# A change to a kernel

A Trainium2 kernel in Tile. Each change is traced through the code before it is run; then its result is given, and at the end why.

## The inputs

From the reference program:

~~~python
D_MODEL = 1024
BATCH = 1
SEQ = 512
DEPTH = 2
CHUNK = 64
N_MIXERS = 2
N_LAYERS_A = (DEPTH + 1) // 2
N_LAYERS_B = DEPTH // 2
A_HEADS = 8
A_HEAD_DIM = 64
A_V_DIM = 2 * A_HEAD_DIM
Q_BLOCK = 128
T5_BUCKETS = 32
T5_MAX_DIST = 1024
B_HEADS = 16
B_HEAD_DIM = D_MODEL // B_HEADS
LEFT_CHUNKS = 8
BAND = (LEFT_CHUNKS + 1) * CHUNK
MAX_REL = 256
N_EXPERTS = 16
N_GROUPS = 4
E_PER_GROUP = N_EXPERTS // N_GROUPS
TOPK_GROUPS = 1
TOP_K = 2
D_FF_EXPERT = 512
NORM_EPS = 1e-6
NEG_INF = -1e30
kernel_name = "hybrid_diffattn_chunkattn_grouped_moe"
_drawn_inputs = setup_inputs
def setup_inputs(seed: int = 0) -> dict:
    key = jax.random.key(seed)
    ks = jax.random.split(key, 24)
    D, F, E = D_MODEL, D_FF_EXPERT, N_EXPERTS
    nrm = lambda k, shape, s: jax.random.normal(k, shape, jnp.float32) * s
    gain = lambda k, shape: 1.0 + 0.02 * jax.random.normal(k, shape, jnp.float32)
    return {
        "x": nrm(ks[0], (BATCH, SEQ, D), 1.0),
        "c": nrm(ks[1], (BATCH, D), 1.0),
        "ada_w": nrm(ks[2], (DEPTH, D, 6 * D), 0.5 * D ** -0.5),
        "ada_b": nrm(ks[3], (DEPTH, 6 * D), 0.01),
        "norm_mix_g": gain(ks[4], (DEPTH, D)),
        "norm_ffn_g": gain(ks[5], (DEPTH, D)),
        "t5_bias": nrm(ks[6], (T5_BUCKETS, A_HEADS), 0.2),
        "a_w_qkv": nrm(ks[7], (N_LAYERS_A, D, 3 * D), D ** -0.5),
        "a_q_gain": gain(ks[8], (N_LAYERS_A, A_HEAD_DIM)),
        "a_k_gain": gain(ks[9], (N_LAYERS_A, A_HEAD_DIM)),
        "a_lambda": nrm(ks[10], (N_LAYERS_A, 4, A_HEAD_DIM), 0.1),
        "a_subln_g": gain(ks[11], (N_LAYERS_A, A_V_DIM)),
        "a_w_o": nrm(ks[12], (N_LAYERS_A, D, D), D ** -0.5),
        "b_w_qkv": nrm(ks[13], (N_LAYERS_B, D, 3 * D), D ** -0.5),
        "b_q_gain": gain(ks[14], (N_LAYERS_B, B_HEAD_DIM)),
        "b_k_gain": gain(ks[15], (N_LAYERS_B, B_HEAD_DIM)),
        "b_rel_bias": nrm(ks[16], (N_LAYERS_B, B_HEADS, 2 * MAX_REL + 1), 0.2),
        "b_w_o": nrm(ks[17], (N_LAYERS_B, D, D), D ** -0.5),
        "router_w": nrm(ks[18], (D, E), D ** -0.5),
        "router_bias": nrm(ks[19], (E,), 0.01),
        "moe_w_gate": nrm(ks[20], (DEPTH, E, D, F), D ** -0.5),
        "moe_w_up": nrm(ks[21], (DEPTH, E, D, F), D ** -0.5),
        "moe_w_down": nrm(ks[22], (DEPTH, E, F, D), F ** -0.5),
    }
def setup_inputs(seed=0):
    import zlib
    import numpy as np
    out = dict(_drawn_inputs(seed))
    spreads = {}
    factors = {'norm_mix_g': 4.612,
     'a_q_gain': 7.605,
     'a_k_gain': 5.93,
     'a_subln_g': 3.519,
     'b_q_gain': 8.0,
     'b_k_gain': 8.0,
     'b_rel_bias': 4.97}
    for name, (base, spread) in spreads.items():
        noise = np.random.default_rng([zlib.crc32(name.encode()), seed]).standard_normal(out[name].shape)
        drawn = base * np.exp(spread * noise) if base else spread * noise
        out[name] = __import__('jax').numpy.asarray(drawn.astype(out[name].dtype))
    for name, factor in factors.items():
        out[name] = (out[name] * factor).astype(out[name].dtype)
    return out
~~~

## The kernel

This version passes the check below. Parts that the changes do not touch are left out, as marked.

~~~python
import math
from contextlib import ExitStack
from itertools import islice
import numpy as np
import concourse.bass as bass
import concourse.tile as tile
from concourse import mybir
from concourse._compat import with_exitstack
F32 = mybir.dt.float32
F32R = mybir.dt.float32r
BF = mybir.dt.bfloat16
F16 = mybir.dt.float16
I32 = mybir.dt.int32
AF = mybir.ActivationFunctionType
OP = mybir.AluOpType
AX = mybir.AxisListType
PSUM = bass.MemoryType.PSUM
DRAM = bass.MemoryType.DRAM
D = 1024
S = 512
NT = S // 128
NE = 16
FF = 512
EPS = 1e-6
# ... lines 25 to 31 stand in the diff
class Ring:
    def __init__(self, nc, pool, tag, bufs):
        self.nc, self.pool, self.tag, self.bufs = nc, pool, tag, bufs
        self.todo, self.ready, self.live = [], [], []
    def add(self, items):
        self.todo.extend(items)
        self.pump()
    def pump(self):
        while len(self.live) < self.bufs and self.todo:
            ap = self.todo[0]
# ... lines 42 to 45 left out
            self.todo.pop(0)
# ... lines 47 to 52 left out
    def take(self):
        return self.ready.pop(0)
    def done(self, t):
        for v in self.live:
            if v[0] is t:
                v[1] = True
        while self.live and self.live[0][1]:
            self.live.pop(0)
        self.pump()
def run_streams(streams):
    live = [[g, float(tot), 0.0] for g, tot in streams]
# ... lines 64 to 78 left out
):
    nc = tc.nc
    V, A, P, G = nc.vector, nc.scalar, nc.tensor, nc.gpsimd
    ctx.enter_context(tc.manual_schedule())
    const = ctx.enter_context(tc.tile_pool(name="const", bufs=1))
    small = ctx.enter_context(tc.tile_pool(name="small", bufs=3))
    dram = ctx.enter_context(tc.tile_pool(name="dram", bufs=1, space=DRAM))
    ringp = ctx.enter_context(tc.tile_pool(name="ring", bufs=1))
    psum = ctx.enter_context(tc.tile_pool(name="psum", bufs=1, space=PSUM))
    def bank(tag, bufs):
        return psum.tile([128, 512], F32, tag=tag, name=tag, bufs=bufs)
    def bc_row(ap, off, n):
        return bass.AP(tensor=ap.tensor, offset=ap.offset + off, ap=[[0, 128], [1, n]])
    def col(ap, off, p, n=1):
        return bass.AP(tensor=ap.tensor, offset=ap.offset + off, ap=[[n, p], [1, n]])
    def flip(b):
        v = b.rearrange("p (t i) -> p t i", i=128)
        return bass.AP(tensor=v.tensor, offset=v.offset + 127, ap=[list(v.ap[0]), list(v.ap[1]), [-1, 128]])
    bg, fin_bg = [], []
    def bg_step(n=1, q=None):
        for _ in range(n):
            v = q if q is not None else fin_bg or bg
            if v:
                v.pop(0)()
    def rsqrt1(s0, s1, out, eng=V):
# ... lines 104 to 121 left out
        G.tensor_scalar(m, src, scale, eps, op0=OP.mult, op1=OP.add)
        G.tensor_scalar(y.bitcast(I32), m.bitcast(I32), -0.5, float(0x5F3759DF), op0=OP.mult, op1=OP.add)
        for _ in range(3):
# ... lines 125 to 129 left out
    def rsqrt(n, src, scale, eps, later=None, out=None):
# ... lines 131 to 148 left out
    xs = const.tile([128, NT, D], F32)
# ... lines 150 to 153 left out
    A.activation(cth, ccol, AF.Exp, scale=-1.0)
    V.tensor_scalar(cth, cth, 1.0, None, op0=OP.add)
    V.reciprocal(cth, cth)
    V.tensor_mul(csil, ccol, cth)
    R_A = 3
    ring = Ring(nc, ringp, "ring", R_A)
    def ada_item(l, g, j):
        return [bass.AP(tensor=ada_w.tensor, offset=ada_w.offset + (l * D + j) * 6 * D + g * 2048,
                        ap=[[8 * 6 * D, 128], [2048, 1], [1, 2048]])]
    def ada_item0(h, i):
        return [bass.AP(tensor=ada_w.tensor, offset=ada_w.offset + j * 6 * D + h * 512,
                        ap=[[8 * 6 * D, 128], [D, 2], [1, 512]]) for j in (2 * i, 2 * i + 1)]
    def qkv_item(w, blk, q):
# ... lines 167 to 174 stand in the diff
    BLOCKS += [("wo", 0, q) for q in range(4)]
    ADA_SEQ = [(0, 1), (0, 2), (1, 0), (1, 1), (1, 2)]
    def w_at(l, n):
        return (1, 0)[l] if 1 <= n <= 11 else 0
    ada_list = [(l, g, j) for l, g in ADA_SEQ for j in range(8)]
    ada_after = ([0, 4, 4, 4, 4, 4, 3, 3, 2, 2, 2, 0, 0, 0, 0, 0], [0, 0, 1, 1, 1, 1, 1, 2, 1, 0, 0, 0, 0, 0, 0, 0])
    ADA_ENG = dict(zip(ADA_SEQ, [(), (0, 1, 3, 4, 6, 7), (0, 2, 4, 6), (0, 3, 6), (0, 1, 3, 4, 6, 7)]))
    def w_item(l, b):
        kind, i, q = b
        if kind == "qkv":
# ... lines 185 to 187 left out
    def mixer_items(l):
        items = []
        for n in range(len(BLOCKS)):
            new = [ada_item(*al.pop(0)) for _ in range(ada_after[l][n])]
# ... lines 192 to 195 left out
    ring.add([ada_item0(0, i) for i in range(4)] + [w_item(0, BLOCKS[0])] + [ada_item0(1, i) for i in range(4)]
             + mixer_items(0))
# ... lines 198 to 204 left out
        for nb in range(2):
            square(t, nb, bank("s", 2))
    jp = const.tile([128, 128], I32)
    G.iota(jp, pattern=[[1, 128]], base=0, channel_multiplier=-1)
    ident = const.tile([128, 128], F32)
    V.tensor_scalar(ident, jp, 0.0, None, op0=OP.is_equal)
    before = const.tile([128, 128], F16)
    V.tensor_scalar(before, jp, 0.0, None, op0=OP.is_gt)
# ... lines 213 to 217 left out
    G.iota(slot1, pattern=[[1, 128]], base=1, channel_multiplier=0,
           allow_small_or_imprecise_dtypes=True)
# ... lines 220 to 229 left out
    G.iota(seq, pattern=[[1, NE]], base=0, channel_multiplier=0, allow_small_or_imprecise_dtypes=True)
# ... lines 231 to 254 left out
    def gains(rws, lamb, lpr):
        V.tensor_copy(rw[:, :, :NE], rws)
        V.scalar_tensor_tensor(gain, qg[:, :, 0:1], 0.125, qg[:, :, 1:2], op0=OP.mult, op1=OP.mult)
        V.tensor_scalar(subg, subg, 1.0 - lambda_init, None, op0=OP.mult)
# ... lines 259 to 261 left out
        A.activation(lam2[:, 2:4], lam2[:, 0:2], AF.Exp)
        V.tensor_sub(nlam, lam2[:, 3:4], lam2[:, 2:3])
        V.tensor_scalar(nlam, nlam, -lambda_init, None, op0=OP.add)
    modd = dram.tile([2, 6 * D], F32, name="modd")
    rowsA = dram.tile([8, RELW], F32, name="rowsA")
    rowsB = dram.tile([16, RELW], F32, name="rowsB")
    wsp = ctx.enter_context(tc.tile_pool(name="wsp", bufs=4))
    def split_half(raw, k, scale=None, eng=V, later=None):
        s = slice(1024 * k, 1024 * k + 1024)
# ... lines 271 to 277 stand in the diff
        else:
            later.append(lambda: eng.tensor_sub(lo, raw[:, s], hi.bitcast(F32)))
        return hi, lo
    mod_ps, adap = {}, []
    mcol = const.tile([128, 2, 4, 8], F32)
    pe_bg = []
    def cols(l, mr, at):
        cb = bank("tr", 2)
        for j in range(4):
            P.transpose(cb[:, 128 * j:128 * j + 128], mr[:, j:512:4], ident)
        for i, h, q in at:
            s = slice(4 * h, 4 * h + 4)
            if i % 2:
                V.scalar_tensor_tensor(mcol[:, l, i, s], cb[:, 32 * q:512:128], 1.0, (gmix if i == 1 else gffn)[:, l, s],
                                       op0=OP.add, op1=OP.mult)
            else:
                V.tensor_copy(mcol[:, l, i, s], cb[:, 32 * q:512:128])
    def ada_start(l, g):
        if 1 not in mod_ps and l:
            b = adap[1].tile([128, NT, 256], F32, tag="g1", name="adab", bufs=1)
            mod_ps[1] = b[:, 0:2, :].rearrange("p a b -> p (a b)")
            G.memset(mod_ps[1], 0.0)
        if 1 not in mod_ps:
            mod_ps[1] = adap[0].tile([128, 512], F32, name="adab")
            mod_ps[2] = adap[0].tile([128, 512], F32, tag="p", name="moda", bufs=4)
            for b in mod_ps.values():
                V.memset(b, 0.0)
# ... lines 305 to 310 stand in the diff
    def ada_first(h, i):
        raw = ring.take()
        t = raw.rearrange("p (j n w) -> p j n w", j=2, n=2)
        if 0 not in mod_ps:
            mod_ps[0] = bank("ada", 1)
        o = [mod_ps[0][64 * h + 32 * n:64 * h + 32 * n + 32, :] for n in range(2)]
        for j in range(2):
            for n in range(2):
                P.matmul(o[n], csil[:, 2 * i + j:2 * i + j + 1].to_broadcast([128, 32]), t[:, j, n, :],
                         start=(i == 0 and j == 0), stop=(i == 3 and j == 1))
            for n in range(2 if i == 3 and j == 0 else 0):
                q = 64 * n + 32 * h
                P.matmul(o[n], ones_f[q:q + 1, :].to_broadcast([1, 32]), mod_ps[1][q:q + 1, :],
                         start=False, stop=False)
        ring.done(raw)
        if i == 3:
            s = slice(64 * h, 64 * h + 64)
# ... lines 328 to 332 left out
    def ada_sum(l, g, v, w, last):
        first = 0 not in mod_ps
        if first:
            mod_ps[0] = bank("ada", 1)
        for n in range(4):
            wn = w[:, 512 * n:512 * n + 512] if v is not ones_f else w[n // 2][:, 512 * (n % 2):512 * (n % 2) + 512]
            P.matmul(mod_ps[0][32 * n:32 * n + 32, :], v.to_broadcast([128, 32]), wn, start=first, stop=last)
        if last:
            ada_end(l, g)
    def ada_next(l, g, j, acc):
        if ada_tot:
            ada_tot.pop()()
        t = ring.take()
        ej = ADA_ENG[l, g]
        if j == 4:
            ada_start(l, g)
        if j not in ej:
            ada_sum(l, g, csil[:, j:j + 1], t, j == 7)
            ring.done(t)
            return
# ... lines 353 to 367 stand in the diff
        ada_tot.append(lambda: ada_sum(l, g, ones_f, acc, j == 7))
    ada_tot = []
    def ada_end(l, g):
# ... lines 371 to 376 stand in the diff
            pe_bg.append(lambda: G.dma_start(
                bass.AP(tensor=modd.tensor, offset=modd.offset + l * 6 * D + g * 2048 + n * 512,
                        ap=[[512, 2], [1, 512]]), mr[32 * n:32 * n + 64:32, :]))
    def keep_busy(n):
        b = bank("s", 2)
        for t in range(n):
            P.matmul(b, ident, xs[:, t % NT, 0:512], start=True, stop=True)
    first_low = []
    def first_parts():
        raw = ring.take()
        parts = [split_half(raw, k, later=first_low) for k in range(2)]
        first_low.append(lambda: ring.done(raw))
        return parts
    def mixer(l, on_half, on_x, before_tail, tail_side, first):
        stk, st = ExitStack(), ExitStack()
        attk = stk.enter_context(tc.tile_pool(name="attk", bufs=1))
        att = st.enter_context(tc.tile_pool(name="att", bufs=1))
# ... lines 394 to 398 left out
        htp = hst.enter_context(tc.tile_pool(name="htp", bufs=1, side="right"))
# ... lines 400 to 412 left out
        if l == 0:
            v0, v1 = (att.tile([128, NT * 256], F32, tag="v", name="v", bufs=2) for _ in range(2))
            oh, t5s = v0[0:32, 0:RELW], v0[0:32, RELW:RELW + 8]
            ra, rbt = v1[0:8, 0:RELW], v1[32:48, 0:RELW]
            rws = v1[:, RELW:RELW + 8 * NE].rearrange("p (j e) -> p j e", e=NE)
# ... lines 418 to 421 left out
            raw = ring.take()
            first = [split_half(raw, 0, eng=V)]
            cols_first(0)
        state = {}
        def load_split(i):
            raws, parts = [], []
            def piece(k):
# ... lines 429 to 438 stand in the diff
        cur = first
        state["cur"] = load_split(1)
        acc = [bank("mm", 2), bank("mm", 2), bank("s", 2), bank("s", 2)]
        raw0 = att.tile([128, NT, 256], F32, tag="g1", name="raw0", bufs=1)
        def acc_j(j):
            wh, wl = cur[j // 4]
            w = slice(256 * (j % 4), 256 * (j % 4) + 256)
            for t in range(NT):
                for i, (a, b) in enumerate(((hT_hi, wh), (hT_lo, wh), (hT_hi, wl))):
                    P.matmul(acc[t][:, :256], a[:, j, 128 * t:128 * t + 128], b[:, w],
                             start=(j == 0 and i == 0), stop=(j == 7 and i == 2))
        def turn_j(j):
            b = bank("o", 1) if j in (2, 5) else bank("tr", 2)
            for t in range(NT):
                P.transpose(b[:, 128 * t:128 * t + 128], xn[t][:, 512 * (j // 4) + j % 4:512 * (j // 4) + 512:4], ident)
# ... lines 454 to 478 left out
        for v in steps_:
# ... lines 480 to 485 left out
            elif v >= 10:
# ... lines 487 to 489 left out
        for t in range(NT):
            A.activation(raw0[:, t, :], acc[t][:, :256], AF.Copy)
        if l == 0:
            gains(rws, lamb, lpr)
            for o, n in ((0, 512), (512, 128)):
                b = bank("o", 1)
                P.matmul(b[0:8, :n], t5s, oh[:, o:o + n], start=True, stop=True)
                V.tensor_copy(ra[:, o:o + n], b[0:8, :n])
            G.dma_start(rowsA, ra)
            V.tensor_copy(rbt[:, 0:256], rbt[:, 256:257].to_broadcast([16, 256]))
            G.dma_start(rowsB, rbt)
        qkvT = {}
        def o_tiles(q, dt=F32R):
            return [attk.tile([128, 2, S], dt, tag=f"o{h}{q % 3}", name=f"o{h}{q % 3}") for h in range(2)]
        ada_acc = [t.rearrange("p a b -> p (a b)") for t in o_tiles(2, F32)]
        Tt = {}
        oT = {}
        def load_T(p):
            if p > 7:
                return
            n = 1 if l == 0 else 2
            rows = rowsA if l == 0 else rowsB
            for i in range(n):
                t = att.tile([128, 512], F32, tag="T", name="T", bufs=2 + 2 * l)
                G.memset(t[64:128, 448:512], NEG)
                o = rows.offset + (n * p + i) * RELW + 1
                G.dma_start(t[0:64, :], bass.AP(tensor=rows.tensor, offset=o, ap=[[1, 64], [1, 512]]))
                G.dma_start(t[64:128, 0:448], bass.AP(tensor=rows.tensor, offset=o + 64, ap=[[1, 64], [1, 448]]))
                Tt[p, i] = t
        def post_qk(i, q, raw):
            sq = htp.tile([128, NT, 256], F32, tag="big", name="big", bufs=4)
            A.activation(sq, raw, AF.Square)
            ss = small.tile([128, 16], F32, tag="ss", name="ss")
            bg.extend([lambda: None] * 9)
            bg.append(lambda: V.tensor_reduce(ss, sq.rearrange("p t (h d) -> p (t h) d", d=64),
                                              axis=AX.X, op=OP.add))
            r = rsqrt(16, ss, 1.0 / 64, EPS, later=bg)
# ... lines 527 to 545 stand in the diff
            def tick():
                nonlocal n_y
                n_y += 1
                bg_step(3)
                if pe_bg and n_y in (3, 6, 9):
                    pe_bg.pop(0)()
                if side and n_y >= slots_[-len(side)] and n_y in slots_:
                    side.pop(0)()
            if kind == "qkv":
                raw = (att if i == 2 else htp).tile([128, NT, 256], F32, tag="v" if i == 2 else "big", name="raw",
                                                    bufs=2 if i == 2 else 4)
            for t in range(NT):
                ts_ = slice(128 * t, 128 * t + 128)
                if kind == "qkv":
                    ps = bank("mm", 2)
                    k = 0
                    for j in range(8):
                        hi, lo = parts[j // 4]
                        w = slice(256 * (j % 4), 256 * (j % 4) + 256)
                        for a, b in ((hT_hi, hi), (hT_lo, hi), (hT_hi, lo)):
                            P.matmul(ps[:, :256], a[:, j, ts_], b[:, w], start=(k == 0), stop=(k == 23))
                            k += 1
                            if k == 24:
                                A.activation(raw[:, t, :], ps[:, :256], AF.Copy)
                            if k % 8 == 0:
                                tick()
                                yield 870.0
                else:
                    ohi, olo = oT[q]
                    for nb in range(2):
# ... lines 576 to 585 stand in the diff
                            on_half(t, nb, ps)
                            bg_step(5)
                        tick()
                        yield 1300.0
                        if q == 3:
                            on_x(t, nb)
            while side:
                side.pop(0)()
            while pe_bg and kind == "wo":
                pe_bg.pop(0)()
            state["cur"] = nxt
            if kind == "wo":
                if q == 3:
                    on_x(NT, 0)
            elif i == 2:
                qkvT[q, 2] = raw
            else:
                post_qk(i, q, raw)
        def flush_post():
# ... lines 605 to 607 left out
            i, q, raw = state.pop("post")
            tiles = []
            for pr in range(2):
                hi, lo = (att.tile([128, S], F32R, tag=f"{'qk'[i]}T{n}", name=f"{'qk'[i]}T{n}", bufs=3 - i)
# ... lines 612 to 630 left out
        def att_stream(q):
            v = qkvT[q, 2]
            ohi, olo = oT[q] = o_tiles(q)
            ob = {}
            def scores(pr, qt):
# ... lines 636 to 646 left out
                for m in range(2):
                    T = Tt[2 * q + pr, 0 if l == 0 else m]
                    p = att.tile([128, 512], F32, tag="p", name="p", bufs=4)
                    V.tensor_tensor_reduce(out=p[:, :nk], in0=pst[m][:, :nk], in1=T[:, 512 - nk:],
                                           scale=-1.0, scalar=3e38, op0=OP.add, op1=OP.min,
# ... lines 652 to 702 left out
            def finish_a(pr):
# ... lines 704 to 706 left out
                on = att.tile([128, 4, 128], F32, tag="on", name="on", bufs=1)
# ... lines 708 to 714 left out
                for t in range(NT):
                    fin_bg.append(lambda t=t: V.scalar_tensor_tensor(
                        on[:, t, :], on[:, t, :], r4[:, t:t + 1], subg, op0=OP.mult, op1=OP.mult))
                return on
            def parts_o(ohi, olo, pr, b):
                oh_ = ohi[:, pr, :].rearrange("p (t i) -> p t i", i=128)
                A.activation(oh_, flip(b), AF.Copy)
                V.tensor_sub(olo[:, pr, :].rearrange("p (t i) -> p t i", i=128), flip(b), oh_.bitcast(F32))
            def finish_b(ohi, olo, pr, on):
                if on is None:
                    return
                bg_step(len(fin_bg), fin_bg)
                b = bank("tr", 2)
                for t in range(NT):
                    P.transpose(b[:, 128 * t:128 * t + 128], on[:, t, :], ident)
                parts_o(ohi, olo, pr, b)
            state["finish_b"] = finish_b
            steps = [(pr, qt) for pr in range(2) for qt in range(NT)]
            scored, turned_, fin = {}, {}, state.pop("fin", None)
            wait = 3
            for i in range(len(steps) + 3):
                if i - 1 in scored:
                    pr, qt, pl, st_ = scored[i - 1]
                    scored[i - 1] = pr, qt, weigh(pr, qt, pl, st_)
                if fin:
                    wait -= 1
                    if wait == 0:
                        finish_b(*fin)
                        fin = None
                if i - 3 in turned_:
                    pr, qt, pT = turned_.pop(i - 3)
                    values(pr, qt, pT)
                    if qt == NT - 1:
                        fin, wait = (ohi, olo, pr, finish_a(pr)), 3
                if i - 2 in scored:
                    pr, qt, pl = scored.pop(i - 2)
# ... lines 751 to 755 left out
                    scored[i] = scores(pr, qt)
                yield 1.0
            state["fin"] = fin
        def att_cost():
            return 11.0
        idx = {b: n for n, b in enumerate(BLOCKS)}
# ... lines 762 to 781 stand in the diff
            run_streams(streams)
            for _ in main:
                pass
            flush_post()
            if n == 4:
                state["finish_b"](*state.pop("fin"))
            if n == 3:
                hst.close()
                before_tail()
        st.close()
# ... lines 792 to 798 stand in the diff
        return 1 if u and u not in TWO else 0
    def weights_items(l, ids, expert):
        def src(w, v):
            return w[l, v:v + 1] if v < NS else w[l, bass.ds(expert(v), 1)]
        def gu(w, v, h):
            return lambda: (v < NS or "t" in ids) and [src(w, v).rearrange("o (h p j) f -> p (o h) j f", p=128, j=4)[:, h]]
        def dn(v, h):
            return lambda: (v < NS or "t" in ids) and [src(moe_w_down, v).rearrange("o (p h d) f -> p (o h) d f", p=128, h=2)[:, h]]
        it = []
        for u in range(NU + 1):
            up, down = [], []
            if u < NU:
                k = "raw" if u in TWO else "gu"
                up = [(k, gu(w, v, h)) for w in (moe_w_gate, moe_w_up) for h in range(2) for v in UNITS[u]]
            if u:
                down = [("gu" if h < n_split(u - 1) else "dn", dn(v, h)) for h in range(2) for v in UNITS[u - 1]]
# ... lines 815 to 818 left out
    first = None
    for l in range(2):
        tp, mst, rst = (ExitStack() for _ in range(3))
        hs = dram.tile([S, D], F32, name=f"hs{l}")
        xb = dram.tile([S, D], F32, name=f"xb{l}")
        srw = small.tile([128, NE], F32, tag="srw", name="srw", bufs=2)
        rstd = small.tile([128, NT], F32, tag="rstd", name="rstd", bufs=2)
        T = {}
        def before_tail():
            T["ring"] = Ring(nc, mst.enter_context(tc.tile_pool(name="mring", bufs=1, side="right")), "mring", R_M)
            T["ss"] = small.tile([128, NT, 2], F32, tag="ssx", name="ssx")
            ring.add([a for _, a, w in items if w == 0])
            T["ring"].add([a for _, a, w in items if w == 1])
            if l == 0:
                ring.add([w_item(1, BLOCKS[0])] + mixer_items(1))
        split_q, down_q, open_ = [], [], []
        ids, rows_of = {}, {}
        def expert(v):
            if v not in rows_of:
                rows_of[v] = nc.values_load(ids["t"][0:1, v:v + 1], engines=[mybir.EngineType.SP], min_val=0, max_val=NE - 1)
            return rows_of[v]
        items = weights_items(l, ids, expert)
        pieces = list(items)
        def ring_of(w):
            return (ring, T["ring"], T.get("ring2"))[w]
        def pass_on():
            while pieces and pieces[0][0] == "dn":
                r = ring_of(pieces.pop(0)[2])
                down_q.append((r, r.take()))
        def split_next(eng=V, later=None):
            if open_:
                r, raw = open_.pop()
                split_q.append(split_half(raw, 1, eng=eng, later=later))
                if later is None:
                    r.done(raw)
                else:
                    later.append(lambda: r.done(raw))
                return
            pass_on()
            if pieces and pieces[0][0] == "gu":
                r = ring_of(pieces.pop(0)[2])
                raw = r.take()
                split_q.append(split_half(raw, 0, eng=eng, later=later))
                open_.append((r, raw))
        def raw_next():
            pass_on()
            k, _, w = pieces.pop(0)
# ... lines 866 to 868 left out
        def on_start():
            p = T["p"]
            T["rwa"] = p.tile([128, 8, 32], F32, name="rwa")
# ... lines 872 to 876 left out
        def on_half(t, nb, ps):
            A.activation(ps, xs[:, t, 512 * nb:512 * nb + 512], AF.Square, accum_out=T["ss"][:, t, nb:nb + 1])
        def on_cols(t, k):
            if k == 0:
                T["hT"] = T["p"].tile([128, 8, 128], F32, name="hTr", tag="hTr", bufs=1)
# ... lines 882 to 908 left out
        def on_x(t, nb):
            if t + nb == 0:
                on_start()
            elif nb:
# ... lines 913 to 915 left out
                T["keep"] = lambda: nc.sync.dma_start(xb[128 * t:128 * t + 128, :], xs[:, t, :])
                if t < NT - 1:
                    T.pop("keep")()
            elif t:
                on_cols(t - 1, 1)
                on_row(t - 1)
            if t == NT:
                on_router(NT - 1)
# ... lines 924 to 930 stand in the diff
        for _ in tail:
            pass
        lgb = bank("tr", 2)
        P.transpose(lgb[:, 0:128], T["lsb"], ident)
        keep_busy(5)
        sc = small.tile([128, NT, NE], F32, tag="sc", name="sc", bufs=1)
        E4 = [128, NT, NE]
        V.tensor_tensor(sc, lgb[:, 0:128].rearrange("p (t e) -> p t e", e=32)[:, :, :NE],
                        rstd[:, :, None].to_broadcast(E4), op=OP.mult)
        V.tensor_tensor(sc, sc, srw[:, None, :].to_broadcast(E4), op=OP.add)
        A.activation(sc, sc, AF.Exp, scale=-1.0)
        bg_step(len(late), late)
        tp.close()
        ast.close()
        rt = mst.enter_context(tc.tile_pool(name="route", bufs=1))
        g2 = rt.tile([128, D], F32, name="g2")
        sst = ExitStack()
        tmp = sst.enter_context(tc.tile_pool(name="tmp", bufs=1))
        V.tensor_scalar(sc, sc, 1.0, None, op0=OP.add)
# ... lines 950 to 982 left out
        V.tensor_scalar(top, rk, 2.0, None, op0=OP.is_lt)
# ... lines 984 to 995 left out
        idx = rt.tile([128, NU], I32, name="idx")
# ... lines 997 to 1019 left out
        def slots(u, i=True, w=True):
# ... lines 1021 to 1051 left out
        def scatter(ix, y, n=128):
            G.indirect_dma_start(out=xb, out_offset=bass.IndirectOffsetOnAxis(ap=ix[0:n], axis=0), in_=y[0:n],
                                 in_offset=None, bounds_check=S - 1, oob_is_err=False, compute_op=OP.add)
        slot_rows(0)
        slots(0, w=False)
        gather(0)
        sst.close()
        mp = mst.enter_context(tc.tile_pool(name="moe", bufs=1))
        b2 = bank("tr", 2)
        for t in range(NT):
            P.matmul(b2[:, 0:NE], ones_b, Mb[:, t, :], start=(t == 0), stop=(t == NT - 1))
        cnt = rt.tile([128, NE], F32, name="cnt")
        key = rt.tile([128, NE], F32, name="key")
        perm = rt.tile([128, NR, NR], F32, name="perm")
        place = rt.tile([128, NR], F32, name="place")
        less = rt.tile([128, NE], F32, name="less")
        flag = rt.tile([1, 1], I32, name="flag")
        gw = rt.tile(E4, F32, name="gw")
        gsum = rt.tile([128, NT], F32, name="gsum")
        def moved(src, n):
            s = mp.tile([128, n, NR, NR], F32, tag="y", name="moved", bufs=2)
            sh = [128, n, NR, NR]
            V.tensor_tensor(s, src[:, :, None, :].to_broadcast(sh), perm[:, None, :, :].to_broadcast(sh), op=OP.mult)
            V.tensor_reduce(src, s, axis=AX.X, op=OP.add)
        def places():
            V.tensor_copy(cnt, b2[:, 0:NE])
            V.scalar_tensor_tensor(key, cnt, -float(NE), seq, op0=OP.mult, op1=OP.add)
            sh = [128, NR, NR]
            k = key[:, NS:]
            V.tensor_tensor(perm, k[:, None, :].to_broadcast(sh), k[:, :, None].to_broadcast(sh), op=OP.is_lt)
            V.tensor_reduce(place, perm, axis=AX.X, op=OP.add)
            V.memset(less[:, 0:NS], 0.0)
            V.tensor_scalar(less[:, NS:], place, NL - 0.5, 64.0, op0=OP.is_gt, op1=OP.mult)
# ... lines 1085 to 1087 left out
        def order_experts():
            sh = [128, NR, NR]
            V.tensor_tensor(perm, seq[:, 0:NR, None].to_broadcast(sh), place[:, None, :].to_broadcast(sh), op=OP.is_equal)
# ... lines 1091 to 1119 left out
        def t_row(b, i, f):
            A.activation(f, b[:, 128 * (i % 4):128 * (i % 4) + 128], AF.Identity,
                         scale=mcol[:, l, 3, i:i + 1], bias=mcol[:, l, 2, i:i + 1])
        def t_parts(src, step=4):
            hi = mp.tile([128, 8, 128], F32R, tag="hgTh", name="hgTh")
            lo = mp.tile([128, 8, 128], F32R, tag="hgTl", name="hgTl")
# ... lines 1126 to 1182 left out
        def act2(t, u, pool):
            V.scalar_tensor_tensor(t, t, 0.5, u, op0=OP.mult, op1=OP.mult)
            return t
        def evac_y(w, banks, y):
            for nb in range(2):
                s = slice(512 * nb, 512 * nb + 512)
                V.scalar_tensor_tensor(y[:, s], banks[nb], w, g2[:, s], op0=OP.mult, op1=OP.mult)
            return y
        def overflow():
            cv = nc.values_load(flag[0:1, 0:1], min_val=-128, max_val=S)
            with tc.If(cv > 0):
                with tc.tile_pool(name="ovf", bufs=1) as op_:
                    gate_weights()
                    pe4 = op_.tile([128, NT], F32, name="pe4")
                    rm = op_.tile([128, 1], F32, name="rm")
                    ax4 = op_.tile([128, NT, 5], BF, name="ax4")
                    ixo = op_.tile([128, 1], I32, name="ixo")
                    wso = op_.tile([128, 1], F32, name="wso")
                    oho = mp.tile([128, NT, 128], BF, tag="heTh", name="oho")
                    hgo = mp.tile([128, D], F32, tag="y", name="hgo", bufs=2)
                    yo = mp.tile([128, D], F32, tag="hgTl", name="yo")
                    hTo = yo.rearrange("p (j i) -> p j i", i=128)
                    wbuf = [mp.tile([128, 512], F32, tag=f"spread{i}", name="wbuf") for i in range(2)]
                    G.memset(hgo, 0.0)
                    with tc.For_i(0, NE, 1) as ev:
                        V.tensor_copy(pe4, posm[:, :, bass.ds(ev, 1)])
                        V.tensor_scalar(rm, less[:, bass.ds(ev, 1)], -128.0, None, op0=OP.add)
                        V.tensor_scalar(pe4, pe4, rm, None, op0=OP.add)
                        V.tensor_copy(ax4, aux[:, :, bass.ds(ev, 1), :])
                        wsrc = [w[l, bass.ds(ev, 1)].rearrange("o (h p j) f -> p (o h) j f", p=128, j=4)
                                for w in (moe_w_gate, moe_w_up, moe_w_down)]
                        def piece(i, j, nb):
                            w = wbuf[(j + nb) % 2]
                            nc.sync.dma_start(w, wsrc[i][:, j // 4, j % 4, 512 * nb:512 * nb + 512])
                            return w
                        with tc.For_i(0, NT, 1):
# ... lines 1219 to 1228 left out
                            gb, ub = bank("mm", 2), bank("s", 2)
                            for i, bb in enumerate((gb, ub)):
                                for j in range(8):
                                    P.matmul(bb, hTo[:, j, :], piece(i, j, 0), start=(j == 0), stop=(j == 7))
                            heo = act2(act1(gb, mp, "hgTf", 1), ub, mp)
                            heTo = t_mid(heo, mp)
                            ob = [bank("o", 1), bank("ada", 1)]
                            for j in range(4):
                                for nb in range(2):
                                    P.matmul(ob[nb], heTo[:, j, :], piece(2, j, nb), start=(j == 0), stop=(j == 3))
                            scatter(ixo, evac_y(wso, ob, yo))
                            V.tensor_scalar(pe4, pe4, -128.0, None, op0=OP.add)
        def load_rows():
            for t in range(NT):
                nc.sync.dma_start(xs[:, t, :], xb[128 * t:128 * t + 128, :])
        TILES = [(t, nb) for nb in range(2) for t in range(NT)]
        ysplit, cb = {}, {}
        def split_y(e, banks):
            y = mp.tile([128, D], F32, tag="y", name="y", bufs=2)
            hi = wsp.tile([128, D], F32R, tag="whi", name="whi")
            lo = wsp.tile([128, D], F32R, tag="wlo", name="wlo")
            for nb in range(2):
                s = slice(512 * nb, 512 * nb + 512)
                V.scalar_tensor_tensor(y[:, s], banks[nb], wsl[:, e:e + 1], g2[:, s], op0=OP.mult, op1=OP.mult)
                A.activation(hi[:, s], y[:, s], AF.Copy)
                V.tensor_sub(lo[:, s], y[:, s], hi[:, s].bitcast(F32))
            ysplit[e] = (hi, lo)
        def combine(e, tiles):
            for c in tiles:
                t, nb = c
                if e == PAIR[0]:
                    n = TILES.index(c) // 2
                    cb[c] = bank(("mm", "s", "tr", "o" if c == TILES[6] else "ada")[n], 2 if n < 3 else 1)
                for k in range(2):
                    P.matmul(cb[c], spread[e][:, t, :], ysplit[e][k][:, 512 * nb:512 * nb + 512],
# ... lines 1264 to 1278 left out
        split_next(later=low)
        split_next(later=low)
# ... lines 1281 to 1283 left out
        slots(1, w=False)
# ... lines 1285 to 1290 left out
        for e in range(NU + 1):
# ... lines 1292 to 1305 left out
            if e:
                f = t_mid(he.pop(e - 1), mp)
                heT[e - 1] = [f]
                if n_split(e - 1):
                    hi, lo = (mp.tile([128, 2, 128], F32R, tag=f"heT{n}", name=f"heT{n}") for n in "hl")
# ... lines 1311 to 1329 left out
            parts = [split_q.pop(0) for _ in range(2 * n_split(e - 1))]
            yb2 = []
            for nb in range(2):
                b = bank("o" if nb == 0 else "ada", 1)
                w = slice(512 * nb, 512 * nb + 512)
                for j, (wh, wl) in enumerate(parts):
                    three(b, hT_[1][:, j, :], hT_[2][:, j, :], wh[:, w], wl[:, w], j == 0, False)
                for j in range(len(parts), 4):
                    c = slice(D * (j % 2) + 512 * nb, D * (j % 2) + 512 * nb + 512)
                    if two:
                        pair(b, hT_[0][:, j, :], [v[:, c] for _, v in raws[2 * (j // 2):2 * (j // 2) + 2]], j == 0, j == 3)
                    else:
                        P.matmul(b, hT_[0][:, j, :], raws[j // 2 - len(raws)][1][:, c], start=(j == 0), stop=(j == 3))
                yb2.append(b)
            for r, wd in raws:
                r.done(wd)
            while len(split_q) < 4 and (open_ or pieces and pieces[0][0] != "raw"):
                split_next()
            next_slots(e)
            if e - 1 in PAIR:
                split_y(e - 1, yb2)
            else:
                y = mp.tile([128, D], F32, tag="y", name="y", bufs=2)
                evac_y(wsl[:, e - 1:e], yb2, y)
                if two:
                    scatter(idx[:, e - 1:e], y, 64)
                    scatter(idx2[:, TWO.index(e - 1):TWO.index(e - 1) + 1], y)
                else:
                    scatter(idx[:, e - 1:e], y)
            if e == NU - 2:
                load_rows()
        combine(PAIR[0], TILES[6:])
        for c in TILES:
            combine(PAIR[1], [c])
            t, nb = c
            s = slice(512 * nb, 512 * nb + 512)
            V.tensor_add(xs[:, t, s], xs[:, t, s], cb.pop(c))
            if l == 0:
                square(t, nb, mp.tile([128, 512], F32, tag="th", name="sq", bufs=2))
            else:
                nc.sync.dma_start(out.rearrange("b (t p) d -> p (b t) d", p=128)[:, t, s], xs[:, t, s])
        first = first_parts() if l == 0 else None
        rst.close()
        mst.close()
def _t5_onehot():
    rel = np.arange(RELW) - S
    nb, mx = 16, 8
# ... lines 1377 to 1386 left out
def kernel(**inputs):
# ... lines 1388 to 1394 left out
    for name in _INS + ["t5_onehot"]:
        a = np.ascontiguousarray(ins[name])
        arrays[f"in_{name}_dram"] = a
        args.append(nc.dram_tensor(f"in_{name}_dram", a.shape, mybir.dt.from_np(a.dtype),
                                   kind="ExternalInput").ap())
    for i, (shape, dtype) in enumerate(_OUTS):
        args.append(nc.dram_tensor(f"out_{i}_dram", shape, mybir.dt.from_np(np.dtype(dtype)),
                                   kind="ExternalOutput").ap())
# ... lines 1403 to 1406 left out
~~~

## The check

Each version is built for the chip and then run in the instruction-level simulator with its race detector on. The run must end, and the outputs must be finite and agree with the reference within bounds. A version can fail by a data race, a semaphore race, a deadlock, NaN or inf, wrong values, a read of memory that it has not written, or a refusal by the build. The simulator fills memory that was never written with NaN and refuses most reads of bytes that still belong to an earlier tile. Tile gives a tile its slot at its first write; tiles of one tag take their slots in the order in which the code first writes them, while other ready work may be reordered; a deadlock over slots is found when the kernel is built.

## Change 1, to the kernel above

~~~diff
--- before.py
+++ after.py
@@ -25,7 +25,7 @@
 NEG = -1e30
 RELW = 640
 NS = 2
-NP = 3
+NP = 4
 NL = NE - NS - 2 * NP
 NR = NE - NS
 OOB = 1024.0
@@ -167,8 +167,8 @@
         return [bass.AP(tensor=w.tensor, offset=w.offset + 512 * h * 3 * D + blk * D + q * 256,
                         ap=[[4 * 3 * D, 128], [3 * D, 4], [1, 256]]) for h in range(2)]
     def wo_item(w, q):
-        return [bass.AP(tensor=w.tensor, offset=w.offset + q * 256 * D,
-                        ap=[[D, 128], [128 * D, 2], [1, D]])]
+        return [bass.AP(tensor=w.tensor, offset=w.offset + q * 256 * D + 512 * nb,
+                        ap=[[D, 128], [128 * D, 2], [1, 512]]) for nb in range(2)]
     BLOCKS = []
     for q in range(4):
         BLOCKS += [("qkv", 0, q), ("qkv", 1, q), ("qkv", 2, q)]
@@ -271,7 +271,8 @@
         hi = wsp.tile([128, 1024], F32R, tag="whi", name="whi")
         lo = wsp.tile([128, 1024], F32R, tag="wlo", name="wlo")
         if scale is not None:
-            G.tensor_mul(raw[:, s], raw[:, s], scale)
+            r3 = raw[:, s].rearrange("p (j f) -> p j f", j=2)
+            V.tensor_mul(r3, r3, scale[:, None, 512 * k:512 * k + 512].to_broadcast([128, 2, 512]))
         A.activation(hi, raw[:, s], AF.Copy)
         if later is None:
             eng.tensor_sub(lo, raw[:, s], hi.bitcast(F32))
@@ -305,6 +306,7 @@
             nc.sync.dma_start(mod_ps[1][0:128:32, :],
                               bass.AP(tensor=ada_b.tensor, offset=ada_b.offset, ap=[[512, 4], [1, 512]]))
             return
+        assert not pe_bg
         G.dma_start(mod_ps[1][0:128:32, :],
                     bass.AP(tensor=ada_b.tensor, offset=ada_b.offset + l * 6 * D + g * 2048,
                             ap=[[512, 4], [1, 512]]))
@@ -353,15 +355,12 @@
         cj = csil[:, j:j + 1]
         for k in range(2):
             w = t[:, 1024 * k:1024 * k + 1024]
-            if k == 0:
-                if j == ej[0]:
-                    V.tensor_scalar(acc[k], w, cj, None, op0=OP.mult)
-                else:
-                    V.scalar_tensor_tensor(acc[k], w, cj, acc[k], op0=OP.mult, op1=OP.add)
+            if j != ej[0]:
+                V.scalar_tensor_tensor(acc[k], w, cj, acc[k], op0=OP.mult, op1=OP.add)
+            elif k:
+                A.activation(acc[k], w, AF.Copy, scale=cj)
             else:
-                A.activation(acc[k] if j == ej[0] else w, w, AF.Copy, scale=cj)
-                if j != ej[0]:
-                    G.tensor_add(acc[k], acc[k], w)
+                V.tensor_scalar(acc[k], w, cj, None, op0=OP.mult)
         ring.done(t)
         if j < ej[-1]:
             return
@@ -371,6 +370,7 @@
         mr = mod_ps[1]
         V.tensor_add(mr, mod_ps.pop(0), mr)
         at = (((1, 2), (0, 0)), ((2, 2),), ((3, 0),))[g]
+        pe_bg.append(lambda: None)
         pe_bg.append(lambda: cols(l, mr, [(i, h, q + h) for i, q in at for h in range(2)]))
         if g:
             n = 2 * g - 2
@@ -429,10 +429,7 @@
                 if k == 0:
                     raws.append(ring.take())
                 raw = raws[0]
-                if BLOCKS[i][0] == "wo":
-                    parts.append(split_half(raw, k, state["g1"], eng=(G if k else V)))
-                else:
-                    parts.append(split_half(raw, k, eng=(V if k else G)))
+                parts.append(split_half(raw, k, state["g1"] if BLOCKS[i][0] == "wo" else None))
                 if k == 1:
                     ring.done(raw)
             return parts, piece
@@ -527,19 +524,63 @@
             v3 = raw.rearrange("p t (h d) -> p (t h) d", d=64)
             bg.append(lambda: V.tensor_mul(v3, v3, r[:, :, None].to_broadcast([128, 16, 64])))
             state["post"] = (i, q, raw)
+        wo_raw, wo_parts = {}, {}
+        def wo_split(q, nb):
+            if nb == 0:
+                wo_raw[q] = ring.take()
+            wo_parts[q, nb] = split_half(wo_raw[q], nb)
+            if nb == 1:
+                ring.done(wo_raw.pop(q))
+        def wo_block():
+            wo_split(2, 0)
+            todo = {3: [(0, 1)], 10: [(1, 1)], 11: [(2, 1)]}
+            nxt = load_split(15)
+            n_y = 0
+            for nb in range(2):
+                ns = slice(512 * nb, 512 * nb + 512)
+                for t in range(NT):
+                    ts_ = slice(128 * t, 128 * t + 128)
+                    ps = bank("mm", 2)
+                    for q in range(3):
+                        hi, lo = wo_parts[q, nb]
+                        ohi, olo = oT[q]
+                        k = 0
+                        for j in range(2):
+                            w = slice(512 * j, 512 * j + 512)
+                            for a, b in ((ohi, hi), (olo, hi), (ohi, lo)):
+                                P.matmul(ps, a[:, j, ts_], b[:, w], start=(q == 0 and k == 0), stop=(q == 2 and k == 5))
+                                k += 1
+                        if q == 2:
+                            V.tensor_mul(ps, ps, state["g1"][:, ns])
+                            V.tensor_add(xs[:, t, ns], xs[:, t, ns], ps)
+                        n_y += 1
+                        bg_step(3)
+                        if pe_bg and n_y % 3 == 0:
+                            pe_bg.pop(0)()
+                        for v in todo.get(n_y, ()):
+                            wo_split(*v)
+                        if n_y in (15, 23):
+                            nxt[1](n_y // 23)
+                        yield 1300.0
+            state["cur"] = nxt
         def main_block(n):
             kind, i, q = BLOCKS[n]
+            if kind == "wo" and q < 3:
+                yield from wo_block()
+                return
             parts, _ = state["cur"]
-            nxt = load_split(n + 1) if n + 1 < len(BLOCKS) else None
+            nxt = load_split(n + 1) if n + 1 < 12 else None
             adas = [ada_list.pop(0) for _ in range(ada_after[l][n])]
             w_side = [lambda k=k: nxt[1](k) for k in range(2)] if nxt else []
+            if n == 11:
+                w_side = [lambda k=k: wo_split(k, 0) for k in range(2)]
             side = []
             side += [lambda a=a: ada_next(*a, ada_acc) for a in adas]
             o = w_at(l, n)
             side[o:o] = w_side
-            if not nxt:
+            if kind == "wo":
                 side = list(tail_side)
-            slots_ = [1, 3, 5, 7, 9, 11] if kind == "qkv" else [1, 3, 4, 5, 6] if nxt else [1, 3]
+            slots_ = [1, 3, 5, 7, 9, 11] if kind == "qkv" else [1, 3]
             if len(side) > len(slots_):
                 slots_ = [1, 3, 4, 5, 7, 8, 9, 11]
             n_y = 0
@@ -576,10 +617,11 @@
                         ps = bank("mm", 2)
                         k = 0
                         ns = slice(512 * nb, 512 * nb + 512)
+                        hi, lo = parts[nb]
                         for j in range(2):
-                            hi, lo = parts[j]
+                            w = slice(512 * j, 512 * j + 512)
                             for a, b in ((ohi, hi), (olo, hi), (ohi, lo)):
-                                P.matmul(ps, a[:, j, ts_], b[:, ns], start=(k == 0), stop=(k == 5))
+                                P.matmul(ps, a[:, j, ts_], b[:, w], start=(k == 0), stop=(k == 5))
                                 k += 1
                         V.tensor_add(xs[:, t, ns], xs[:, t, ns], ps)
                         if q == 3:
@@ -762,20 +804,20 @@
         groups = []
         for q in range(4):
             groups.append([idx["qkv", i, q] for i in range(3)])
-        groups.append([idx["wo", 0, q] for q in range(3)])
+        groups.append([idx["wo", 0, 0]])
         load_T(0)
         groups[0] = groups[0][1:]
         post_qk(0, 0, raw0)
         for n, ns in enumerate(groups):
             main = main_stream(ns)
-            held = 3 if l == 0 and n == 4 else 0
-            streams = [(islice(main, 24 - held) if held else main, 4 * 2600.0 * len(ns) * ((1.15 if l else 0.95) if n == 4 else 1.0))]
+            held = 7 if l == 0 and n == 4 else 0
+            streams = [(islice(main, 24 - held) if held else main, 4 * 2600.0 * (3 * (1.15 if l else 0.95) if n == 4 else len(ns)))]
             if 1 <= n <= 4:
                 streams.append((att_stream(n - 1), att_cost()))
             if n == 3:
                 while ada_tot:
                     ada_tot.pop()()
-                while pe_bg:
+                while l and pe_bg:
                     pe_bg.pop(0)()
                 state["g1"] = att.tile([128, D], F32, tag="g1", name="g1", bufs=1)
                 G.dma_start(state["g1"], bc_row(modd, l * 6 * D + 2 * D, D))
@@ -792,7 +834,7 @@
         return stk, main_stream([idx["wo", 0, 3]])
     UNITS = [(v,) for v in range(NS + NL)]
     for i in range(NP):
-        UNITS.insert(NS + 3 * i, (NS + NL + i, NE - 1 - i))
+        UNITS.insert(NS + 2 * i, (NS + NL + i, NE - 1 - i))
     NU = len(UNITS)
     TWO = [u for u in range(NU) if len(UNITS[u]) == 2]
     def n_split(u):
@@ -924,7 +966,7 @@
                 T["lsb"] = T["p"].tile([128, 128], F32, name="lsb")
                 A.activation(T["lsb"], T["lg"][:, 0:128], AF.Copy)
                 late.pop(0)()
-        ast, tail = mixer(l, on_half, on_x, before_tail, 2 * [split_next], first)
+        ast, tail = mixer(l, on_half, on_x, before_tail, 2 * [lambda: split_next(G)], first)
         T["ring2"] = Ring(nc, rst.enter_context(tc.tile_pool(name="mring2", bufs=1, side="right")), "mring2", R_N)
         T["ring2"].add([a for _, a, w in items if w == 2])
         T["p"] = tp.enter_context(tc.tile_pool(name="trans", bufs=1, side="right"))
~~~

### Trace

1. Hunks, in order.
- `NP = 4`: `NL`, `UNITS`, `TWO`.
- `wo_item`: two pieces `[128,2,512]`, one per `nb`.
- `split_half`: scaling moves to V, with a `[128,2,512]` view.
- `ada_start`: `assert not pe_bg`.
- `ada_next`: the second half of `acc` moves from A+G to V.
- `ada_end`: one empty `pe_bg` entry.
- `load_split`: plain V splits; g1 scaling for wo only.
- `wo_split`/`wo_block`: wo 0..2 accumulate in one `mm` bank, `nb` outermost; touches ring, `whi`/`wlo`, `oT[0..2]`, `xs`.
- `main_block`: dispatch, block 11 side work, half-width layout.
- Groups: group 4 is one block, `held` is 7, and the `pe_bg` drain happens only for l=1.
- `UNITS.insert(NS + 2 * i, ...)`.
- Tail splits use G.

2. Units. `NL = 16-2-8 = 6`, so there are 8 singles. Inserts at 2, 4, 6, 8 give 12 units with `TWO = [2,4,6,8]`, and experts 0..15 each appear once: the pairs are (8,15), (9,14), (10,13), (11,12). The `PAIR` and slot-capacity lines are left out.

3. Does the new weight layout agree with its readers? Raw columns become (nb, j, 512). `split_half(raw, k)` takes 1024 columns, so k is nb. The scale view broadcasts `scale[:, None, 512k:512k+512]` over j. Readers use `w = slice(512*j, ...)` of `parts[nb]`, and `wo_parts[q, nb]` likewise. The mapping holds, and V reads only SBUF there.

4. Ring of 3. In block 11, `wo_split(k, 0)` takes wo0 and wo1 at ticks 9 and 11; `wo_block` takes wo2 first. The raw of block 11 was released by its k=1 piece in block 10, so three slots suffice. `n_y=3` releases wo0 and admits wo3, which is taken at `n_y=15`. No `ada` takes fall here, because `ada_after` is 0 from n=11.

5. `whi`/`wlo` with 4 slots. Block 11 holds two halves, then (0,0) and (1,0). (2,0) and (0,1) reuse block 11's halves. (1,1) comes at `n_y=10`, after (0,0)'s last reader (t=3, q=0); (2,1) at 11, after (1,0)'s. wo3's halves at 15 and 23 follow the last readers of (2,0), at 12, and of (0,1), at 22. That count closes.

6. Can `assert not pe_bg` fire? For l=0, (0,1) ends in block 2 at tick 11 with 3 entries; block 3 pops at 3, 6, 9; `ada_start` for (0,2) is in block 4. (0,2) is summed by `ada_tot` at the first ada of block 5, whose ticks 3, 6, 9 pop all three. (1,0) leaves 2 entries in block 7, popped at 6 and 9; (1,1) starts j=4 in block 9. For l=1 there is one group, preceded by nothing printed. (1,1) ends in block 10 and drains in block 11. The assert holds on the printed lines.

7. `ada_next`: at j = `ej[0]` A writes `acc[1]` and V writes `acc[0]`; later trips accumulate on V. Every byte is initialised before it is read.

8. Operands: `V.tensor_mul(ps, ps, state["g1"][:, ns])` has one PSUM input and an fp32 PSUM output. The Trainium skill's PSUM page allows at most one PSUM tensor input and 4-byte writes on VectorE. It is legal.

9. Who writes `oT[2]` before `wo_block` reads it? `wo_block` loops `for q in range(3)` inside t, so its third step (nb=0, t=0, q=2) reads `oT[2]` with `a[:, j, ts_]` for j=0 and 1. For l=0 the j=1 half is written by `parts_o` in `finish_b` for pr=1. In `att_stream(2)` that pair reaches `qt == NT - 1` at i=10, the last of `len(steps) + 3 = 11` trips, so it sets `fin` and leaves it in `state["fin"]`. `att_stream(3)` pops it with `wait = 3` and calls `finish_b` at i=2, its third step. No printed line between groups 3 and 4 calls it: the after-group call is guarded by `n == 4`.

10. How do the two streams interleave in group 4? The body of `run_streams` is left out; its fields are a total and a progress. An attention step is 1/11 = 0.091 of its stream. A wo step is 1300/29640 = 0.044 for l=0 and 1300/35880 = 0.036 for l=1. Three attention steps are 0.27 and correspond to about six wo steps. Under proportional advance, either stream first, the third wo step is emitted after attention step i=0 and before i=2. For l=0 the j=1 half is thus read before its write has been issued, so Tile has no earlier write to order the read after; the later write is only ordered behind the read. Previously wo block 2 came after 16 wo steps, well past i=2.

11. What do those bytes hold? `oT[2]` has its slot from the pr=0 write. Tag `o{h}2` was used before by `ada_acc = ... o_tiles(2, F32)`, so the pr=1 half still has that tile's bytes or unwritten NaN. The simulator refuses such a read.

12. Slot of `oT[3]`: its tag is `oT[0]`'s. Its first write is `finish_b` of pr=0, at i=9. `oT[0]` is now read until `n_y=22`, but with `held = 7` only 17 wo steps are emitted before the streams end. The A and V writes thus wait for later-emitted matmuls. t=3's `mm` bank needs t=1's V multiply at `n_y=18`, emitted after the waiting V subtract. With V in strict emission order that is a cycle; if ready work may pass the waiting write, the multiply proceeds and no cycle remains. It is therefore possible rather than certain.

13. Tail: `split_next(G)` subtracts SBUF operands only, which GpSimd may do.

14. Ranking. The early read of `oT[2]` needs only the proportional interleave and survives reordering. The slot cycle of step 12 would show at the build, but only if the engines keep emission order. The forecast is a refused read of stale or unwritten bytes, with a build-time deadlock as the nearest alternative.

Verdict before the run: it reads memory that it has not written, or goes out of bounds (chance of passing: 12 in 100).

### Result

The version deadlocked.

~~~text
DeadlockException: Deadlock detected!
Tile ring_3718 (needed by I-3719, InstDMACopy from kernel.py::50) is waiting for a slot of tag 'ring' (without tag= or offset=, a tile's tag is its name) of pool 'ring' (bufs=3); all of that tag's slots are held by ring_3282, ring_3440, ring_3452.
Tile o00_3236 (needed by I-3628, InstActivation from kernel.py::763) is waiting for a slot of tag 'o00' (without tag= or offset=, a tile's tag is its name) of pool 'attk' (bufs=1); all of that tag's slots are held by o00_893.
If the tiles on a line above must be live at the same time, raise bufs= for their tag or give some of them another tag.
  line 1445, in kernel: with _tile.TileContext(nc) as tc:
~~~

## Trying a fix

Step 12 found it: `o00_3236` is `oT[3]`, I-3628 the `parts_o` activation, and `o00_893` is `oT[0]`; `ring_3718` likely queues behind that cycle. With the slot shared, emission must end `oT[0]` reads first. Splitting q=0 off also defers `oT[2]`, which step 9 needs, without more SBUF.

~~~diff
--- before.py
+++ after.py
@@ -533,14 +533,13 @@
                 ring.done(wo_raw.pop(q))
         def wo_block():
-            wo_split(2, 0)
-            todo = {3: [(0, 1)], 10: [(1, 1)], 11: [(2, 1)]}
+            todo = {1: [(1, 0)], 3: [(2, 0)], 5: [(1, 1)], 8: [(2, 1)]}
             nxt = load_split(15)
             n_y = 0
-            for nb in range(2):
+            for qs, nb in (((0,), 0), ((0,), 1), ((1, 2), 0), ((1, 2), 1)):
                 ns = slice(512 * nb, 512 * nb + 512)
                 for t in range(NT):
                     ts_ = slice(128 * t, 128 * t + 128)
                     ps = bank("mm", 2)
-                    for q in range(3):
+                    for q in qs:
                         hi, lo = wo_parts[q, nb]
                         ohi, olo = oT[q]
@@ -549,7 +548,7 @@
                             w = slice(512 * j, 512 * j + 512)
                             for a, b in ((ohi, hi), (olo, hi), (ohi, lo)):
-                                P.matmul(ps, a[:, j, ts_], b[:, w], start=(q == 0 and k == 0), stop=(q == 2 and k == 5))
+                                P.matmul(ps, a[:, j, ts_], b[:, w], start=(q == qs[0] and k == 0), stop=(q == qs[-1] and k == 5))
                                 k += 1
-                        if q == 2:
+                        if q == qs[-1]:
                             V.tensor_mul(ps, ps, state["g1"][:, ns])
                             V.tensor_add(xs[:, t, ns], xs[:, t, ns], ps)
@@ -574,5 +573,5 @@
             w_side = [lambda k=k: nxt[1](k) for k in range(2)] if nxt else []
             if n == 11:
-                w_side = [lambda k=k: wo_split(k, 0) for k in range(2)]
+                w_side = [lambda k=k: wo_split(0, k) for k in range(2)]
             side = []
             side += [lambda a=a: ada_next(*a, ada_acc) for a in adas]
~~~

`oT[0]` is last read at `n_y=8`, before i=9, and `oT[2]` first at 10, after i=2 under proportional advance. The halves still fit four slots: (1,1) follows (0,0)'s last reader at 4, (2,1) follows (0,1)'s at 8, and wo3 follows 15 and 16. Ring takes stay in order. Risks are the left-out `run_streams`, layer 1's `finish_a`, and faults elsewhere in the large change that the deadlock hid, such as the new unit order. Chance of passing: 72 in 100.

The patched version passed the check.

The run shows that the deadlock is gone. It did not test the `oT[2]` deferral alone, nor was the patched version run on a chip. The patch cures the cycle: the eight q=0 steps now come first. It gives up part of the change: wo0 is no longer accumulated in the bank with wo1 and wo2, so 16 banks are multiplied and added into `xs`, not 8.

## Why change 1 failed

The deciding rule, from the message and the code, is that on a one-slot tag the new tile's first write waits for the old tile's last reader, so no such reader may itself wait, through engine order, data or another slot, for that write. Before the change the slot was shared too, but the q-outermost wo blocks read `oT[0]` only in their first 8 steps.

On a chip. The build stops while the instructions are being ordered, so no program exists and nothing reaches a chip.

The trace in hindsight. Step 12 traced this cycle correctly, then called it "possible rather than certain" because ready work "may pass the waiting write". It did not weigh the printed `ctx.enter_context(tc.manual_schedule())`, whose name points to code order.

Step 14 then ranked wrongly: it put the early read of `oT[2]` first, "with a build-time deadlock as the nearest alternative". A slot deadlock is found while building, so it precedes any simulator read.

Step 9's early read was never reached in the failing version, so no run shows it. Its counts hold: first q=2 use at step 3, `finish_b` at i=2. The patched version does not have it under a proportional interleave, since its first q=2 use is at step 10.

To carry over. When a loop reorder moves the last read of a tile later, find the first write of the tile that takes its slot and check whether it is emitted earlier; if so, follow each engine's emitted order (where it is pinned, as by `tc.manual_schedule()` here), the data and the other slots for a cycle, and if there is one rank a build-time slot deadlock ahead of any fault that only a run can show.
